# A change to a kernel

A Trainium2 kernel in raw Bass. Each change is traced through the code before it is run; then its result is given, and at the end why.

## The inputs

From the reference program:

~~~python
D_MODEL = 1024
BATCH = 1
SEQ = 256
DEPTH = 1
CONV_DIM = 512
CONV_WIDTH = 3
N_HEADS = 16
N_KV_HEADS = 4
HEAD_DIM = 64
GROUP = N_HEADS // N_KV_HEADS
CMP_LEN = 32
CMP_STRIDE = 16
CMP_HIDDEN = 256
SEL_LEN = 64
SEL_TOP = 16
WINDOW = 512
Q_BLOCK = 64
N_NSA_BRANCHES = 3
D_FF = -(-8 * D_MODEL // (3 * 256)) * 256
EPS = 1e-6
Q_COLS = N_HEADS * HEAD_DIM
KV_COLS = N_KV_HEADS * HEAD_DIM
IN_SIZES = (CONV_DIM, CONV_DIM, CONV_DIM, Q_COLS,
            KV_COLS, KV_COLS, KV_COLS, KV_COLS, KV_COLS, KV_COLS,
            N_NSA_BRANCHES * N_HEADS, D_MODEL, D_MODEL)
IN_COLS = sum(IN_SIZES)
MIX_WIDTH = D_MODEL
DA_HEADS = 4
DA_QK_DIM = 64
DA_V_DIM = 2 * DA_QK_DIM
DA_WIDTH = DA_HEADS * DA_V_DIM
GLA_HEADS = 4
GLA_V_DIM = 64
GLA_K_DIM = GLA_V_DIM // 2
GLA_WIDTH = GLA_HEADS * GLA_V_DIM
GLA_GATE_RANK = 16
GLA_GATE_NORM = 16.0
GLA_CHUNK = 64
POOL_WINDOWS = (2, 4, 8, 16)
POOL_GROUPS = 4
POOL_WIDTH = MIX_WIDTH - DA_WIDTH - GLA_WIDTH
DA_V_COLS = DA_WIDTH
def setup_inputs(seed=0):
    out = dict(first_inputs(seed))
    for name, value in second_inputs(seed + 1).items():
        if name != "x":
            out[name + "_2"] = value
    return out
def setup_inputs(seed=0):
    import zlib
    import numpy as np
    out = dict(_drawn_inputs(seed))
    spreads = {}
    factors = {'cmp_pos_k': 21.53, 'lambda_vecs_2': 4.532, 'gla_gate_b_2': 5.755}
    for name, (base, spread) in spreads.items():
        noise = np.random.default_rng([zlib.crc32(name.encode()), seed]).standard_normal(out[name].shape)
        drawn = base * np.exp(spread * noise) if base else spread * noise
        out[name] = jnp.asarray(drawn.astype(out[name].dtype))
    for name, factor in factors.items():
        out[name] = (out[name] * factor).astype(out[name].dtype)
    return out
~~~

## The kernel

This version passes the check below. Parts that the changes do not touch are left out, as marked.

~~~python
import math
import numpy as np
from contextlib import ExitStack
import concourse.bass as bass
from concourse import mybir
F32 = mybir.dt.float32
F32R = mybir.dt.float32r
I32 = mybir.dt.int32
BF16 = mybir.dt.bfloat16
ALU = mybir.AluOpType
ACT = mybir.ActivationFunctionType
AX = mybir.AxisListType
S = 256
# ... lines 14 to 16 left out
SLOT = 2048
NRAW, NSPL = 4, 3
NCH = 20
# ... lines 20 to 23 left out
        self.e, self.sem, self.n = e, sem, 0
# ... lines 25 to 32 left out
    def take(self, n, sem, value):
        if n in self.until:
            self.e.wait_ge(*self.until[n])
        self.until[n] = (sem, value)
def flatten(v):
    return v.rearrange("p a b -> p (a b)")
def halves(h):
    return slice(512 * h, 512 * h + 512)
def program(nc, A, out):
    with ExitStack() as ctx:
        def sb(name, shape, dt=F32):
            return ctx.enter_context(nc.sbuf_tensor(name, shape, dt))
        def sem(name):
            return ctx.enter_context(nc.semaphore("s_" + name))
# ... lines 47 to 49 left out
        AA = sb("AA", [128, NCH, 2, S], F32R)
        RAW = [sb(f"RAW{i}", [128, SLOT]) for i in range(NRAW)]
        HI = [sb(f"HI{i}", [128, SLOT], F32R) for i in range(NSPL)]
        LO = [sb(f"LO{i}", [128, SLOT], F32R) for i in range(NSPL)]
        QT = sb("QT", [128, 2, 4, S])
# ... lines 55 to 57 left out
        PT = sb("PT", [128, 2, 512])
# ... lines 59 to 62 left out
        TMP = sb("TMP", [128, 2, 512])
        ident = sb("ident", [128, 128])
# ... lines 65 to 70 left out
        W2K = sb("W2K", [128, 2, 128])
        W2V = sb("W2V", [128, 2, 64])
        HT = sb("HT", [128, 2, 2, 60])
        KC = sb("KC", [128, 2, 64])
        GATE = sb("GATE", [128, 2, 3, 16])
# ... lines 76 to 78 left out
        CST = sb("CST", [128, 512])
        OH = sb("OH", [33, 384])
        REL = sb("REL", [33, 4])
# ... lines 82 to 96 stand in the diff
        SCALED2 = [flatten(v[:, :, :]) for v in (PR, TMP)]
        SCRAP2 = flatten(PT[:, :, :])
        QK = flatten(SGC[:, :, :]).rearrange("p (t n) -> p t n", t=2)
        V2 = flatten(SGA[:, 0:4, :]).rearrange("p (t n) -> p t n", t=2)
        GQ, GK, LR, ONES = QT[:, 1, 0, :], QT[:, 1, 1, :], QT[:, 1, 2, :], QT[:, 1, 3, :]
# ... lines 102 to 114 left out
        POOLED = [CG[:, 1, :], flatten(LV[:, :, :])]
        MX = 8
        POOL_STEPS = 16
        x_in = [sem(f"x_in{i}") for i in range(4)]
        unit0_in, row_in = sem("unit0_in"), sem("row_in")
# ... lines 120 to 126 stand in the diff
        gate_sb = sem("gate_sb")
        gain2, final_x, normal_x, pool_step = sem("gain2"), sem("final_x"), sem("normal_x"), sem("pool_step")
        states0, scan_ones, lr_act = sem("states0"), sem("scan_ones"), sem("lr_act")
# ... lines 130 to 133 left out
        turn_pe, turn_hi, turn_lo = sem("turn_pe"), sem("turn_hi"), sem("turn_lo")
        keys_pe, keys_sb = sem("keys_pe"), sem("keys_sb")
# ... lines 136 to 145 stand in the diff
        weight_sb, pturn_pe, pturn_sb, o_pe = sem("weight_sb"), sem("pturn_pe"), sem("pturn_sb"), sem("o_pe")
        cg_pe, cg_sb, up_pe, up_sb, bg_pe, bg_sb = (sem(n) for n in ("cg_pe", "cg_sb", "up_pe", "up_sb", "bg_pe", "bg_sb"))
# ... lines 148 to 156 left out
        tm_pe, tm_sb, fm_pe, fm_sb = sem("tm_pe"), sem("tm_sb"), sem("fm_pe"), sem("fm_sb")
# ... lines 158 to 160 left out
        z_pe, z_mul, z_dve, z_act, soft_act = (sem(n) for n in ("z_pe", "z_mul", "z_dve", "z_act", "soft_act"))
# ... lines 162 to 169 left out
        units = []
        def cols(w, c0, n, done, value):
            units.append((w.rearrange("(t p) n -> p t n", p=128)[:, :, c0:c0 + n], w.shape[0] // 128, n, done, value))
        def wrows(w, k0, done, value):
            units.append((w.rearrange("(t p) n -> p t n", p=128)[:, k0:k0 + 2, :], 2, w.shape[1], done, value))
        def ffn_units(g, u, d, ff0, acc0):
            for lo, hi in ((0, 6), (6, 11)):
                for i in range(lo, hi):
                    cols(g, 256 * i, 256, fg_pe, ff0 + 2 * i + 2)
                    cols(u, 256 * i, 256, fu_pe, ff0 + 2 * i + 2)
                for i in range(lo, hi):
                    wrows(d, 2 * i, acc_pe, acc0 + (42 if i == 9 else 4 * i + 4))
        w1 = A["w_in"][0]
        QO, KO, GBO = 1536, 2560, 4096
        cols(w1, KO + 512, 256, keys_pe, 2)
# ... lines 185 to 198 stand in the diff
        for i in range(2):
            for o, done in ((512, cg_pe), (1024, up_pe), (0, bg_pe)):
                cols(w1, o + 256 * i, 256, done, 2 * i + 2)
        for i in range(4):
            cols(w1, GBO + 48 + 256 * i, 256, gate_pe, 2 * i + 2)
# ... lines 204 to 207 left out
        for i in range(4):
            cols(A["w_attn_out"][0], 256 * i, 256, mix_pe, 2 * i + 2)
        for i in range(4):
            wrows(A["w_o"][0], 2 * i, acc_pe, (4, 8, 14, 16)[i])
        ffn_units(A["w_gate"][0], A["w_up"][0], A["w_down"][0], 0, 16)
        w2in = A["w_in_2"][0]
# ... lines 214 to 220 stand in the diff
        cols(w2in, 2320, 256, tm_pe, 14)
        cols(w2in, 1280, 256, tm_pe, 16)
        cols(w2in, 2064, 256, tm_pe, 18)
        for i, value in ((3, 64), (0, 68), (1, 74), (2, 76)):
            wrows(A["w_out_2"][0], 2 * i, acc_pe, value)
        ffn_units(A["w_gate_2"][0], A["w_up_2"][0], A["w_down_2"][0], 22, 76)
        landed, total = [], [0] * NRAW
# ... lines 228 to 234 stand in the diff
        steps, ends = [], []
        for t in range(2):
            for c in range(2):
                steps += in_round(c, t, 0) + ([(None, 0, t, 0)] if c == 0 else []) + in_round(c, t, 1)
                ends.append(len(steps) - 1)
        NSTEP = len(steps)
        CMP = [s for s in range(NSTEP) if steps[s][0] is None]
        SCORE, OB = [B[2], B[3], B[4]], B[7]
        begins, score_no = [], []
        for s in range(NSTEP):
            if steps[s][0] is None or steps[s][1] % 2 == 0:
                begins.append(s)
            score_no.append(len(begins))
        FILL_AT = [2 if i % 4 == 0 else 1 for i in range(NSTEP + 2)]
# ... lines 249 to 256 stand in the diff
                return ring[i % size][:, :].rearrange("p (t j h d) -> p t j h d", h=2, j=2, d=64)[:, :, k, :, :]
            return ring[i % size][:, k * nk * n // 2:(k + 1) * nk * n // 2]
# ... lines 259 to 270 left out
        def _(e):
            for h in range(2):
                e.dma_start(X[:, 0, halves(h)], A["x"][0, 0:128, halves(h)]).then_inc(x_in[h], 16)
                if h == 0:
                    e.dma_start(GAIN[0:128:64, :], A["g_mix"][0, :].rearrange("(a n) -> a n", a=2)).then_inc(row_in, 16)
            for i, (src, nk, n, _, _) in enumerate(units):
                if i >= NRAW:
                    e.wait_ge(split_lo, 2 * (i - NRAW) + 2)
                dst = RAW[i % NRAW][:, 0:nk * n].rearrange("p (t n) -> p t n", t=nk)
                if i == 0:
                    e.dma_start(dst[:, 0:4, :], src[:, 0:4, :]).then_inc(unit0_in, 16)
                    e.dma_start(dst[:, 4:8, :], src[:, 4:8, :]).then_inc(raw_in[0], 16)
                    for h in range(2):
                        e.wait_ge(x_in[2 + h], 16)
                elif len(src.shape) == 4:
                    for h in range(2):
                        e.dma_start(dst[:, :, 128 * h:128 * h + 128], src[:, :, h, :]).then_inc(raw_in[i % NRAW], 16)
                else:
                    e.dma_start(dst, src).then_inc(raw_in[i % NRAW], 16)
# ... lines 290 to 295 left out
        def _(e):
            def gain(i, src):
                e.dma_start(GB[:, i, :], src.partition_broadcast(128)).then_inc(gain_in[i], 16)
            e.memset(ones[:, :], 1.0).then_inc(setup, 1)
            e.memset(ident[:, :], 0.0).then_inc(setup, 1)
# ... lines 301 to 304 left out
            def root(n, dst, src, k=2):
                e.wait_ge(mean_sb, n)
                e.tensor_tensor(dst, src, ROOT[:, 0:k], ALU.pow).then_inc(root_sb, 1)
            e.dma_start(VR[0:12, :], A["conv_w"][0].rearrange("k (c p) -> (k c) p", p=128)).then_inc(rows_in, 16)
            e.dma_start(VR[12:28, :], A["cmp_pos_k"][0].rearrange("(l a) d -> l (a d)", a=2)).then_inc(rows_in, 16)
            e.dma_start(VR[28:44, :], A["cmp_pos_v"][0].rearrange("(l a) d -> l (a d)", a=2)).then_inc(rows_in, 16)
            e.dma_start(VR[44:46, :], A["pool_scale_2"][0, :].rearrange("(c p) -> c p", p=128)).then_inc(rows_in, 16)
            e.dma_start(VR[46:47, :], A["gla_gate_b_2"]).then_inc(rows_in, 16)
            e.wait_ge(setup, HALF)
            root(1, ST[:, 6:8], ST[:, 4:6])
            for i, n in ((47, "q_norm_g_2"), (48, "k_norm_g_2"), (50, "gla_norm_g_2")):
                for a in range(2):
                    e.dma_start(VR[i:i + 1, 64 * a:64 * a + 64], A[n]).then_inc(rows_in, 16)
            e.dma_start(VR[49:50, :], A["da_subln_g_2"]).then_inc(rows_in, 16)
# ... lines 319 to 325 left out
                            pattern=[[-1, 128]], channel_multiplier=1).then_inc(setup, 1)
            e.memset(maskc[:, :, :], 0.0).then_inc(setup, 1)
# ... lines 328 to 334 stand in the diff
                e.dma_start(W2K[:, :, 64 * c:64 * c + 64], A["cmp_w2_k"][0].rearrange("(t p) n -> p t n", p=128)).then_inc(first_in, 16)
            e.dma_start(W2V[:, :, :], A["cmp_w2_v"][0].rearrange("(t p) n -> p t n", p=128)).then_inc(first_in, 16)
# ... lines 337 to 341 left out
            e.dma_start(OH[:, :], A["c_onehot"]).then_inc(first_in, 16)
            e.dma_start(REL[0:32, :], A["rel_bias_2"]).then_inc(first_in, 16)
            e.wait_ge(setup, GMASK)
# ... lines 345 to 351 stand in the diff
            e.wait_ge(setup, FAR)
            e.memset(hmask[:, :], 0.0).then_inc(setup, 1)
# ... lines 354 to 360 left out
            def gates(dst, first):
                for ch in range(8):
                    e.wait_ge(gate_tanh, first + ch + 1)
                    e.tensor_scalar(dst[:, ch, :], dst[:, ch, :], 0.5, 0.5, ALU.mult, ALU.add).then_inc(gate_sb, 1)
# ... lines 365 to 431 left out
        def _(e):
            own = Own(e, act_step)
            for h in range(2):
                e.dma_start(X[:, 1, halves(h)], A["x"][0, 128:256, halves(h)]).then_inc(x_in[2 + h], 16)
            def hi(i, k=None):
                for k in (0, 1) if k is None else (k,):
                    if i == 0 and k == 0:
                        e.wait_ge(unit0_in, 16)
                    elif k == 0 or i == 0:
                        e.wait_ge(raw_in[i % NRAW], landed[i])
                        if i >= NSPL:
                            e.wait_ge(units[i - NSPL][3], units[i - NSPL][4])
                    e.activation(pieces(HI, NSPL, i, k), pieces(RAW, NRAW, i, k), ACT.Copy).then_inc(split_hi, 1)
            def turned(n, bank, c0, t):
                e.wait_ge(turn_pe, n + 1 - 4 * (n >= 8))
                e.activation(AH[:, c0:c0 + 4, t * 128:t * 128 + 128], bank[:, :].rearrange("p (c q) -> p c q", c=4),
                             ACT.Copy).then_inc(turn_hi, 1)
# ... lines 449 to 457 left out
            for h in range(2):
                e.wait_ge(gained_sb, 2 + h)
                e.activation(TOK[:, 1, halves(h)], TOK[:, 1, halves(h)], ACT.Copy, scale=ST[:, 7:8]).then_inc(scaled_act, 1)
# ... lines 461 to 467 left out
            def keys(br, c):
                e.wait_ge(keys_pe, 2 * br + c + 1)
                e.activation(KT[:, br, c, :], B[c][:, 0:S], ACT.Copy).then_inc(keys_sb, 1)
            def values(br, t):
                e.wait_ge(vals_pe, 2 * br + t + 1)
                e.activation(VV[:, br, t, :], B[t][:, 0:256], ACT.Copy).then_inc(vals_sb, 1)
            keys(0, 0)
            hi(2, 0)
            keys(0, 1)
            hi(2, 1)
# ... lines 478 to 530 stand in the diff
                k, q = s % 2, s % 3
                e.wait_ge(most_sb, s + 1)
                if s >= 2:
# ... lines 534 to 544 left out
            def turned_weights(s):
                e.wait_ge(pturn_pe, s + 1)
                dst = PT[:, s % 2, :]
                if s in CMP:
                    dst = TMP[:, steps[s][2], :]
                elif s >= 2:
                    e.wait_ge(o_pe, s - 1)
                e.activation(dst, B[5 + s % 2][:, :], ACT.Copy).then_inc(pturn_sb, 1)
            def taken(n):
                e.wait_ge(o_pe, ends[n] + 1)
                d = slice(n // 2 * 128, n // 2 * 128 + 128)
                e.activation(AH[:, 12 + 4 * (n % 2):16 + 4 * (n % 2), d], OB[:, :].rearrange("p (c q) -> p c q", c=4),
                             ACT.Copy).then_inc(turn_hi, 1)
            def gates(dst, u, first):
                for i in range(4):
                    hi(u + i + 2)
                    for c in range(2):
                        ch = 2 * i + c
                        e.wait_ge(gate_pe, first + ch + 1)
                        e.activation(dst[:, ch, :], B[c][:, 0:S], ACT.Tanh, scale=0.5).then_inc(gate_tanh, 1)
# ... lines 565 to 685 left out
            def token_major(n, bank, dst, t):
                e.wait_ge(tm_pe, n)
                e.activation(dst, bank[:, 0:256], ACT.Copy, scale=ST[:, 28 + t:29 + t]).then_inc(tm_sb, 1)
            def qk_squares(part):
                for t in range(2):
                    e.wait_ge(tm_sb, 4 * part + 3 + t)
                    c = halves(part)
                    e.activation(SCALED2[t][:, c], QK[:, t, c], ACT.Square, scale=0.125).then_inc(qk_sq, 1)
            def qk_turned(part, dst, col):
                for t in range(2):
                    e.wait_ge(qkturn_pe, 2 * part + t + 1)
                    e.activation(dst[:, :, t * 128:t * 128 + 128], B[5 + t][:, :].rearrange("p (h q) -> p h q", h=4),
                                 ACT.Copy, scale=VT[:, col:col + 1]).then_inc(qkturn_sb, 1)
# ... lines 699 to 708 left out
            hi(U_TWO + 4)
            qk(2, (4, 1))
            spread(2)
            hi(U_TWO + 5)
# ... lines 713 to 719 stand in the diff
            hi(U_TWO + 6, 1)
            hi(U_TWO + 7)
# ... lines 722 to 729 left out
            def decays():
                e.wait_ge(scan_dve, 1)
                e.activation(E1, BB, ACT.Exp, scale=1.0 / 16).then_inc(decay_act, 1)
                e.activation(E2, BB, ACT.Exp, scale=-1.0 / 16).then_inc(decay_act, 1)
                e.wait_ge(scan_dve, 2)
                for c in range(4):
                    e.activation(KE[:, 64 * c:64 * c + 64], BB[:, 64 * c:64 * c + 64], ACT.Exp, bias=ST[:, 16 + c:17 + c],
                                 scale=-1.0 / 16).then_inc(decay_act, 1)
# ... lines 738 to 748 left out
            def second_turned(i):
# ... lines 750 to 752 left out
                e.activation(PT[:, i % 2, :], B[(5, 5, 6)[i]][:, :], ACT.Copy).then_inc(d_turn_sb, 1)
# ... lines 754 to 759 left out
            def mixed(n, pe, src, dst, col):
# ... lines 761 to 763 left out
                e.activation(dst, src, ACT.Copy, scale=VT[:, col:col + 1]).then_inc(mturn_hi, 1)
# ... lines 765 to 818 left out
        def _(e):
            own = Own(e, dve_step)
            def lo(i, k=None):
                for k in (0, 1) if k is None else (k,):
                    e.wait_ge(split_hi, 2 * i + k + 1)
                    e.tensor_tensor(pieces(LO, NSPL, i, k), pieces(RAW, NRAW, i, k), pieces(HI, NSPL, i, k),
                                    ALU.subtract).then_inc(split_lo, 1)
            def turned(n, bank, c0, t):
                e.wait_ge(turn_hi, n + 1)
                d = slice(t * 128, t * 128 + 128)
                e.tensor_tensor(AL[:, c0:c0 + 4, d], bank[:, :].rearrange("p (c q) -> p c q", c=4), AH[:, c0:c0 + 4, d],
                                ALU.subtract).then_inc(turn_lo, 1)
            def rsqrt(dst, ms, n):
# ... lines 832 to 834 left out
                for i in range(3):
# ... lines 836 to 840 left out
                    last = e.scalar_tensor_tensor(dst if i == 2 else y, t, 1.5, y, ALU.add, ALU.mult)
# ... lines 842 to 849 left out
            e.scalar_tensor_tensor(ST[:, 4:6], ST[:, 0:4:2], EPS, ST[:, 1:4:2], ALU.add, ALU.add).then_inc(mean_sb, 1)
# ... lines 851 to 865 left out
            def block_sums(kv, src, c):
# ... lines 867 to 870 left out
                for half in range(2):
                    for par in range(2):
                        s0 = B[c][half * 64:half * 64 + 64, par:S]
                        i0 = bass.AP(s0.tensor, s0.offset, [list(s0.ap[0]), [2, 16], [16, 15]])
                        pos = VT[par * 64:par * 64 + 64, 12 + 16 * kv:28 + 16 * kv]
                        x = e.tensor_tensor(xv[par * 64:par * 64 + 64, :, 2 * c + half, :], i0,
                                            pos.unsqueeze(2).to_broadcast([64, 16, 15]), ALU.add)
# ... lines 878 to 885 stand in the diff
            block_low(0, SGC)
            lo(3, 1)
            block_sums(1, SGA, 0)
            lo(4)
            block_sums(1, SGA, 1)
# ... lines 891 to 912 stand in the diff
                k, q = s % 2, s % 3
                br, g, t, h0 = steps[s]
                e.wait_ge(score_pe, score_no[s])
                if br is None:
# ... lines 917 to 921 left out
                    for c in range(2):
                        dst, src = compressed_scores(SCORE[q], pr, c)
# ... lines 924 to 930 left out
                    e.tensor_tensor(pr, pr, nm.unsqueeze(2).to_broadcast([128, 16, 32]), ALU.subtract).then_inc(most_sb, 1)
# ... lines 932 to 935 left out
            def weights(s):
# ... lines 937 to 939 left out
                gate = GATE[:, t, 0, :] if br is None else GATE[:, t, 1 + br, 4 * g + h0:4 * g + h0 + n]
# ... lines 941 to 953 left out
            def taken(n):
                e.wait_ge(turn_hi, 5 + n)
                d, c = slice(n // 2 * 128, n // 2 * 128 + 128), 12 + 4 * (n % 2)
                e.tensor_tensor(AL[:, c:c + 4, d], OB[:, :].rearrange("p (c q) -> p c q", c=4), AH[:, c:c + 4, d],
                                ALU.subtract).then_inc(turn_lo, 1)
# ... lines 959 to 1127 left out
            def feature_major(n, bank, dst, p=128, scale=1.0):
                e.wait_ge(fm_pe, n)
                e.scalar_tensor_tensor(dst, bank[0:p, 0:S], scale, RR[0:p, :], ALU.mult, ALU.mult).then_inc(fm_sb, 1)
# ... lines 1131 to 1284 left out
        def _(e):
            take = Banks(e).take
            def unit_ready(i, k):
                e.wait_ge(split_lo, 2 * i + k + 1)
            def chunks(nk, part):
                return range(nk) if part is None else range(part * nk // 2, (part + 1) * nk // 2)
            def stationary(i, c0, dst, ch, new, when=None, n=128):
                hi, lo, nk = view(HI, i), view(LO, i), units[i][1]
                heads = len(units[i][0].shape) == 4
                for t in range(nk):
                    if heads and t == 0:
                        unit_ready(i, c0 // 128)
                    elif new and t == 0:
                        unit_ready(i, 0 if when else 1)
                    elif new and when and t == nk // 2:
                        unit_ready(i, 1)
                    if when and t % (nk // 2) == 0:
                        e.wait_ge(when[0], when[1 + 2 * t // nk])
                    ah, al = AH[:, ch + t, :], AL[:, ch + t, :]
                    for k, (w, a) in enumerate(((hi, ah), (hi, al), (lo, ah))):
                        x = e.matmul(dst, w[:, t, c0:c0 + n], a, start=(t == 0 and k == 0),
                                     stop=(t == nk - 1 and k == 2))
                return x
            def both(i, c0, dst, ch, new, when=None, part=None):
                hi, lo, nk = view(HI, i), view(LO, i), units[i][1]
# ... lines 1310 to 1325 left out
            def moving(i, c0, n, dst, ch, tt, new, first=True, last=True, when=None, part=None):
                hi, lo, nk = view(HI, i), view(LO, i), units[i][1]
# ... lines 1328 to 1362 left out
            def keys(i, br, c):
                take(c, keys_sb, 2 * br + c + 1)
                stationary(i, 128 * c, B[c][:, 0:S], 0, c == 0).then_inc(keys_pe, 1)
            def values(i, br, t):
                take(t, vals_sb, 2 * br + t + 1)
                moving(i, 0, 256, B[t][:, 0:256], 0, t, t == 0).then_inc(vals_pe, 1)
# ... lines 1369 to 1393 left out
            e.transpose(B[5][:, 0:51], VR[0:51, :], ident[0:51, 0:51]).then_inc(rows_pe, 1)
            for kv in range(2):
# ... lines 1396 to 1446 stand in the diff
            def scores(s):
                br, g, t, h0 = steps[s]
                if br is None:
# ... lines 1450 to 1478 left out
            def outputs(s):
                k = s % 2
                br, g, t, h0 = steps[s]
                first, last = s == 0 or s - 1 in ends, s in ends
# ... lines 1483 to 1497 left out
                blocks = PT[:, k, :].rearrange("p (b a q) -> p a b q", a=2, q=128)
                for kb in range(t + 1):
                    for odd in range(2):
                        r = slice(64 * odd, 64 * odd + 64)
                        v = VV[:, br, kb, 64 * g:64 * g + 64]
                        if t == 0:
                            o, w = 256 * (g % 2), blocks[:, odd]
                            dst = OB[r, o:o + 256].rearrange("p (b q) -> p b q", b=2)
                        else:
                            o, w = 256 * (g % 2) + 64 * h0, PT[:, k, 256 * odd + 128 * kb:256 * odd + 128 * kb + 128]
                            dst = OB[r, o:o + 128]
# ... lines 1509 to 1600 left out
            def ffn(first, f0, resid0, n, nspread, targets, turns, begin):
                for i in range(11):
                    g, u = ffn_unit(first, "gate", i), ffn_unit(first, "up", i)
                    for c in range(2):
                        if i == 0:
                            both(g, 128 * c, B[c], 0, c == 0, (turn_lo, n + 2, n + 4) if c == 0 else None,
                                 part=1).then_inc(fg_pe, 1)
# ... lines 1608 to 1624 left out
            def spread(n, bank):
                e.wait_ge(diag_sb, 2 * n)
                take(bank, spread_sb, n)
                e.matmul(B[bank][:, 0:S], ones[:, :], PT[:, 0, 0:S], start=True, stop=True).then_inc(spread_pe, 1)
# ... lines 1629 to 1632 left out
            def qk_begun(t):
                take((1, 0)[t], tm_sb, t + 1)
                moving(U_TWO, 0, 256, B[(1, 0)[t]][:, 0:256], 0, t, t == 0, when=(turn_lo, 14, 16) if t == 0 else None, part=0)
            last_pair(U_WO + 2, acc_banks, 4, mix_lo, (6, 8), [TOK[:, t, :] for t in range(2)], 8, gate_begun(U_FF1, 0, 8))
            ffn(U_FF1, 0, 4, 8, 1, SCALED2, 12, qk_begun)
            def token_major(i, n, banks):
                for t in range(2):
# ... lines 1640 to 1649 stand in the diff
                w = 128 * (t + 1)
                for m in range(2):
# ... lines 1652 to 1658 left out
            def second_turn(i):
                bank = (5, 5, 6)[i]
# ... lines 1661 to 1665 left out
            def second_outputs(i):
                t, h0, n = SECOND[i]
                w, bank = 128 * (t + 1), (7, 4)[t]
# ... lines 1669 to 1684 left out
            for t in range(2):
                moving(U_TWO, 0, 256, B[(1, 0)[t]][:, 0:256], 0, t, t == 0, when=(turn_lo, 14, 16) if t == 0 else None,
                       part=1).then_inc(tm_pe, 1)
# ... lines 1688 to 1691 left out
            def qk_turn(part):
                for t in range(2):
                    e.wait_ge(qkn_sb, 2 * part + t + 1)
                    take(5 + t, qkturn_sb, 2 * part + t + 1)
                    for h in range(4):
                        o = 512 * part + 128 * h
# ... lines 1698 to 1709 stand in the diff
            second_scores(0)
            token_major(U_TWO + 6, 9, (0, 1))
            second_scores(1)
            token_major(U_TWO + 7, 11, (7, 4))
# ... lines 1714 to 1838 left out
~~~

## The check

Each version is built for the chip and then run in the instruction-level simulator with its race detector on. The run must end, and the outputs must be finite and agree with the reference within bounds. A version can fail by a data race, a semaphore race, a deadlock, NaN or inf, wrong values, a read of memory that it has not written, or a refusal by the build. The simulator fills memory that was never written with NaN and refuses most reads of bytes that still belong to an earlier tile.

## Change 1, to the kernel above

~~~diff
--- before.py
+++ after.py
@@ -82,15 +82,16 @@
         ones = sb("ones", [128, 128])
         RR = sb("RR", [128, S])
         LV = sb("LV", [128, 4, 64])
-        GW = sb("GW", [16, 128])
+        GW = sb("GW", [80, 128])
         PW = sb("PW", [128, 2, 64])
         ROOT = sb("ROOT", [128, 8])
         hmask = sb("hmask", [128, 256])
+        SUMS = sb("SUMS", [128, 64])
         B = [ctx.enter_context(nc.psum_tensor(f"B{i}", [128, 512], F32)) for i in range(8)]
         bias_rows = nc.dram_tensor("bias_rows", (4, 128, ROW), F32, kind="Internal").ap()
         AH, AL = AA[:, :, 0, :], AA[:, :, 1, :]
-        BLOCKS = [AA[:, 12 + 4 * kv:16 + 4 * kv, :, :].rearrange("p c a n -> p (c a n)").rearrange("p (a n) -> p a n", a=2)
-                  for kv in range(2)]
+        BLOCKS = [AA[:, 12 + 4 * kv:16 + 4 * kv, :, :].rearrange("p c a n -> p (c a n)")
+                  .rearrange("p (l a n) -> p l a n", a=2, n=64) for kv in range(2)]
         VB = SGA[:, 4:8, :]
         BI = QT[:, 0, :, :].rearrange("p a b -> p (a b)").rearrange("p (h k) -> p h k", h=4)
         G2 = flatten(SGA[:, 0:4, :])
@@ -120,7 +121,7 @@
         raw_in = [sem(f"raw_in{i}") for i in range(NRAW)]
         gain_in = [sem("gain0_in"), sem("gain1_in")]
         rows_in, first_in, second_in = sem("rows_in"), sem("first_in"), sem("second_in")
-        FIRST_IN, SECOND_IN = 80, 48
+        FIRST_IN, SECOND_IN = 80, 64
         bias_moved, out_done = sem("bias_moved"), sem("out_done")
         setup = sem("setup")
         ONE, IDENT, HALF, IDENTB, MASKF, MASKC, KC0, VB0, UP0, GMASK, FAR, HMASK = 1, 3, 4, 6, 8, 10, 11, 12, 13, 16, 17, 22
@@ -136,10 +137,10 @@
         vals_pe, vals_sb = sem("vals_pe"), sem("vals_sb")
         rows_pe, rows_sb = sem("rows_pe"), sem("rows_sb")
         block_pe, block_sb, block_hi, block_lo = sem("block_pe"), sem("block_sb"), sem("block_hi"), sem("block_lo")
-        gates_pe, gates_tanh, gturn_pe, gates_sb = sem("gates_pe"), sem("gates_tanh"), sem("gturn_pe"), sem("gates_sb")
+        gates_pe, gates_act, gturn_pe, gates_sb = sem("gates_pe"), sem("gates_act"), sem("gturn_pe"), sem("gates_sb")
         q_pe, q_sb = sem("q_pe"), sem("q_sb")
         hid_pe, hid_act, hid_dve = sem("hid_pe"), sem("hid_act"), sem("hid_dve")
-        hturn_pe, hturn_sb = sem("hturn_pe"), sem("hturn_sb")
+        hturn_pe, pads = sem("hturn_pe"), sem("pads")
         ck_pe, ck_sb, cv_pe, cv_sb = sem("ck_pe"), sem("ck_sb"), sem("cv_pe"), sem("cv_sb")
         rel_pe, rel_sb = sem("rel_pe"), sem("rel_sb")
         score_pe, masked_sb, most_sb, exp_sb = sem("score_pe"), sem("masked_sb"), sem("most_sb"), sem("exp_sb")
@@ -185,14 +186,16 @@
         cols(w1, KO, 256, block_pe, 2)
         cols(w1, KO + 256, 256, block_pe, 4)
         cols(w1, GBO, 48, gates_pe, 1)
+        U_Q, U_HID = (4, 7, 10, 11), (5, 8)
         for u in range(4):
             c, jj = u // 2, u % 2
             units.append((w1.rearrange("(t p) n -> p t n", p=128)[:, :, QO + 512 * c:QO + 512 * c + 512]
                           .rearrange("p t (h j) -> p t h j", h=2)[:, :, :, 128 * jj:128 * jj + 128], 8, 256, q_pe, 2 * u + 2))
-        for kv, n in enumerate(("cmp_w1_k", "cmp_w1_v")):
-            for i in range(2):
-                units.append((A[n][0].rearrange("(t p) n -> p t n", p=128)[:, 8 * i:8 * i + 8, :], 8, 256,
-                              hid_pe, 2 * kv + i + 1))
+            if u < 2:
+                n = ("cmp_w1_k", "cmp_w1_v")[u]
+                for i in range(2):
+                    units.append((A[n][0].rearrange("(t p) n -> p t n", p=128)[:, 8 * i:8 * i + 8, :], 8, 256, hid_pe,
+                                  2 * u + i + 1))
         cols(w1, KO + 768, 256, vals_pe, 2)
         cols(w1, KO + 1024, 256, keys_pe, 4)
         cols(w1, KO + 1280, 256, vals_pe, 4)
@@ -214,7 +217,7 @@
         for i, o in enumerate((0, 256, 512)):
             cols(w2in, o, 256, tm_pe, 2 * i + 2)
         cols(w2in, 768, 256, tm_pe, 8)
-        cols(w2in, 2048, 128, fm_pe, 1)
+        cols(w2in, 2048, 16, fm_pe, 1)
         cols(w2in, 1536, 256, fm_pe, 3)
         cols(w2in, 1792, 256, tm_pe, 10)
         cols(w2in, 1024, 256, tm_pe, 12)
@@ -228,7 +231,7 @@
         for i, unit in enumerate(units):
             total[i % NRAW] += 32 if len(unit[0].shape) == 4 else 16
             landed.append(total[i % NRAW])
-        U_KEYS, U_BLOCK, U_GATES, U_Q, U_HID, U_VALS = 0, 1, 3, 4, 8, 12
+        U_KEYS, U_BLOCK, U_GATES, U_VALS = 0, 1, 3, 12
         U_FILL, U_MIX, U_WO, U_FF1, U_TWO, U_OUT, U_FF2 = 13, 31, 35, 39, 72, 83, 87
         def in_round(c, t, br):
             return [(br, 2 * c + half, t, h0) for h0 in range(0, 4, 4 // (t + 1)) for half in range(2)]
@@ -249,8 +252,14 @@
         def view(ring, i):
             _, nk, n, _, _ = units[i]
             return ring[i % NSPL][:, 0:nk * n].rearrange("p (t n) -> p t n", t=nk)
+        def beside(i):
+            return HI[i % NSPL][:, 0:1024].rearrange("p (t a n) -> p t a n", a=2, n=64)
         def pieces(ring, size, i, k):
             src, nk, n, _, _ = units[i]
+            if n < 64:
+                if ring is RAW:
+                    return ring[i % size][:, 0:nk * n].rearrange("p (t n) -> p t n", t=nk)[:, 4 * k:4 * k + 4, :]
+                return beside(i)[:, 4 * k:4 * k + 4, (0 if ring is HI else 1), 0:n]
             if len(src.shape) == 4:
                 if ring is RAW:
                     return ring[i % size][:, :].rearrange("p (t h j d) -> p t j h d", h=2, j=2, d=64)[:, :, k, :, :]
@@ -328,7 +337,11 @@
             e.wait_ge(setup, 9)
             e.affine_select(out=maskc[:, :, :], in_=maskc[:, :, :], compare_op=ALU.is_ge, fill=NEG, base=-31,
                             pattern=[[128, 2], [-16, 32]], channel_multiplier=1).then_inc(setup, 1)
+            e.memset(GW[:, :], 0.0).then_inc(pads, 1)
+            e.tensor_tensor(SUMS[:, :], ident[:, 0:64], ident[:, 64:128], ALU.add).then_inc(pads, 1)
             e.memset(KC[:, :, :], 0.0).then_inc(setup, 1)
+            for kv in range(2):
+                e.memset(BLOCKS[kv][:, :, 0, 60:64].bitcast(F32), 0.0).then_inc(pads, 1)
             e.memset(VB, 0.0).then_inc(setup, 1)
             e.memset(UP[:, :, 0:2], 0.0).then_inc(setup, 1)
             for c in range(2):
@@ -345,7 +358,9 @@
             e.memset(REL[32:33, :], NEG).then_inc(setup, 1)
             e.dma_start(LV[:, :, :], A["lambda_vecs_2"][0].rearrange("a d -> (a d)").partition_broadcast(128)
                         .rearrange("p (a d) -> p a d", a=4)).then_inc(second_in, 16)
-            e.dma_start(GW[:, :], A["gla_gate_w_2"][0]).then_inc(second_in, 16)
+            e.wait_ge(pads, 1)
+            for r in (0, 64):
+                e.dma_start(GW[r:r + 16, :], A["gla_gate_w_2"][0]).then_inc(second_in, 16)
             e.dma_start(PW[:, :, :], A["pool_w_2"][0].rearrange("(c a) i o -> (a i) c o", a=2)).then_inc(second_in, 16)
             gain(0, A["g_final"])
             gain(1, A["g_ffn"][0, :])
@@ -478,53 +493,67 @@
             hi(3)
             def block_high(kv, src):
                 e.wait_ge(block_sb, 2 * kv + 2)
-                e.activation(BLOCKS[kv][:, 0, 0:960], flatten(src[:, 0:4, :])[:, 0:960], ACT.Copy).then_inc(block_hi, 1)
+                e.activation(BLOCKS[kv][:, :, 0, 0:60], flatten(src[:, 0:4, :])[:, 0:960].rearrange("p (l n) -> p l n", n=60),
+                             ACT.Copy).then_inc(block_hi, 1)
             block_high(0, SGC)
             hi(4)
             block_high(1, SGA)
             hi(5)
             e.wait_ge(gates_pe, 1)
-            e.activation(TMP[0:48, 0, 0:S], B[2][0:48, 0:S], ACT.Tanh, scale=0.5).then_inc(gates_tanh, 1)
-            for u in range(4):
-                c, jj = u // 2, u % 2
-                if u > 0:
-                    hi(U_Q + u + 2)
-                for k in range(2):
-                    if u == 0:
-                        hi(U_Q + 2, k)
-                    e.wait_ge(q_pe, 2 * u + k + 1)
-                    e.activation(QT[:, c, 2 * jj + k, :], B[k][:, 0:S], ACT.Copy, scale=0.125).then_inc(q_sb, 1)
-            for kv in range(2):
-                hi(U_HID + 2 * kv + 2)
-                hi(U_HID + 2 * kv + 3)
-                hid = TMP[0:60, kv, 0:256]
+            e.activation(TMP[0:112, 0, 0:S], B[2][0:112, 0:S], ACT.Copy).then_inc(gates_act, 1)
+            def queries(u, k):
+                e.wait_ge(q_pe, 2 * u + k + 1)
+                e.activation(QT[:, u // 2, 2 * (u % 2) + k, :], B[k][:, 0:S], ACT.Copy, scale=0.125).then_inc(q_sb, 1)
+            def hidden(kv):
                 e.wait_ge(hid_pe, 2 * kv + 2)
-                if kv == 0:
-                    e.wait_ge(gturn_pe, 1)
-                e.activation(hid, B[kv][0:60, 0:256], ACT.Square).then_inc(hid_act, 1)
+                e.activation(TMP[0:124, kv, 0:256], B[3 + kv][0:124, 0:256], ACT.Copy).then_inc(hid_act, 1)
+            def hidden_square(kv):
+                e.wait_ge(hturn_pe, kv + 1)
+                e.activation(TMP[:, kv, 256:376], B[5 + kv][:, 0:120], ACT.Square).then_inc(hid_act, 1)
+            def hidden_tanh(kv):
                 e.wait_ge(hid_dve, 2 * kv + 1)
-                e.activation(hid, hid, ACT.Tanh, scale=math.sqrt(2.0 / math.pi)).then_inc(hid_act, 1)
-            def turned_hidden(kv):
-                e.wait_ge(hturn_pe, kv + 1)
-                e.activation(HT[:, kv, :, :], B[5 + kv][:, 0:120].rearrange("p (c n) -> p c n", c=2), ACT.Copy,
-                             scale=0.5).then_inc(hturn_sb, 1)
-            turned_hidden(0)
-            hi(U_VALS + 2)
-            values(0, 0)
-            turned_hidden(1)
-            values(0, 1)
+                e.activation(TMP[:, kv, 256:376], TMP[:, kv, 256:376], ACT.Tanh,
+                             scale=math.sqrt(2.0 / math.pi)).then_inc(hid_act, 1)
+            hi(6, 0)
+            queries(0, 0)
+            hi(6, 1)
+            e.wait_ge(gturn_pe, 1)
+            e.activation(GATE[:, :, :, :].rearrange("p t c h -> p (t c h)"), B[6][:, 0:96], ACT.Tanh, scale=0.5).then_inc(gates_act, 1)
+            queries(0, 1)
+            hi(7)
+            hi(8)
+            hidden(0)
+            hi(9)
+            queries(1, 0)
+            hidden_square(0)
+            queries(1, 1)
+            hidden_tanh(0)
+            hi(10)
+            hi(11)
+            hidden(1)
+            hi(12)
+            queries(2, 0)
+            hidden_square(1)
+            queries(2, 1)
+            hidden_tanh(1)
+            hi(13)
+            queries(3, 0)
             e.wait_ge(ck_pe, 1)
             e.wait_ge(setup, KC0)
             for half in range(2):
                 r = slice(64 * half, 64 * half + 64)
                 e.activation(KC[r, :, 32 * half:32 * half + 15],
-                             B[0][r, 0:60].rearrange("p (c h n) -> p c h n", c=2, h=2)[:, :, half, :],
-                             ACT.Copy).then_inc(ck_sb, 1)
+                             B[2][r, 0:60].rearrange("p (c h n) -> p c h n", c=2, h=2)[:, :, half, :], ACT.Copy,
+                             scale=0.5).then_inc(ck_sb, 1)
+            queries(3, 1)
+            hi(U_VALS + 2)
             e.wait_ge(cv_pe, 1)
             e.wait_ge(setup, VB0)
             for j in range(4):
                 e.activation(VB[32 * j:32 * j + 15, :, 64 * j:64 * j + 64],
-                             B[1][0:15, 0:256].rearrange("p (g d) -> p g d", g=4), ACT.Copy).then_inc(cv_sb, 1)
+                             B[7][0:15, 0:256].rearrange("p (g d) -> p g d", g=4), ACT.Copy, scale=0.5).then_inc(cv_sb, 1)
+            values(0, 0)
+            values(0, 1)
             e.wait_ge(rel_pe, 1)
             e.activation(OH[0:4, :], B[0][0:4, 0:ROW], ACT.Copy).then_inc(rel_sb, 1)
             def exponents(s):
@@ -713,7 +742,7 @@
             qk(3, (2, 3))
             qk_squares(1)
             e.wait_ge(fm_pe, 1)
-            e.activation(LR[0:16, :], B[0][0:16, 0:S], ACT.Copy).then_inc(lr_act, 1)
+            e.activation(LR[0:80, :], B[0][0:80, 0:S], ACT.Copy).then_inc(lr_act, 1)
             hi(U_TWO + 6, 0)
             e.wait_ge(scales_sb, 1)
             qk_turned(0, QT2, 47)
@@ -878,8 +907,8 @@
                 x.then_inc(block_sb, 1)
             def block_low(kv, src):
                 e.wait_ge(block_hi, kv + 1)
-                e.tensor_tensor(BLOCKS[kv][:, 1, 0:960], flatten(src[:, 0:4, :])[:, 0:960], BLOCKS[kv][:, 0, 0:960],
-                                ALU.subtract).then_inc(block_lo, 1)
+                e.tensor_tensor(BLOCKS[kv][:, :, 1, 0:60], flatten(src[:, 0:4, :])[:, 0:960].rearrange("p (l n) -> p l n", n=60),
+                                BLOCKS[kv][:, :, 0, 0:60], ALU.subtract).then_inc(block_lo, 1)
             block_sums(0, SGC, 0)
             lo(3, 0)
             block_sums(0, SGC, 1)
@@ -891,22 +920,26 @@
             block_low(1, SGA)
             lo(5)
             lo(6)
-            e.wait_ge(gturn_pe, 1)
-            e.tensor_scalar(GATE[:, :, :, :].rearrange("p t c h -> p (t c h)"), B[6][:, 0:96], 0.5, 0.5, ALU.mult,
-                            ALU.add).then_inc(gates_sb, 1)
             lo(7)
+            e.wait_ge(gates_act, 2)
+            gate = GATE[:, :, :, :].rearrange("p t c h -> p (t c h)")
+            e.tensor_scalar(gate, gate, 0.5, 0.5, ALU.mult, ALU.add).then_inc(gates_sb, 1)
             lo(8)
             lo(9)
-            for kv in range(2):
-                lo(U_HID + 2 * kv + 2)
-                lo(U_HID + 2 * kv + 3)
-                hid, x = TMP[0:60, kv, 0:256], B[kv][0:60, 0:256]
-                e.wait_ge(hid_act, 2 * kv + 1)
+            def hidden(kv):
+                hid, x = TMP[:, kv, 256:376], B[5 + kv][:, 0:120]
+                e.wait_ge(hid_act, 3 * kv + 2)
                 own.step(e.tensor_scalar(hid, hid, 0.044715, 1.0, ALU.mult, ALU.add))
                 own.wait()
                 e.tensor_tensor(hid, hid, x, ALU.mult).then_inc(hid_dve, 1)
-                e.wait_ge(hid_act, 2 * kv + 2)
-                e.scalar_tensor_tensor(hid, hid, 1.0, x, ALU.add, ALU.mult).then_inc(hid_dve, 1)
+                e.wait_ge(hid_act, 3 * kv + 3)
+                e.scalar_tensor_tensor(flatten(HT[:, kv, :, :]), hid, 1.0, x, ALU.add, ALU.mult).then_inc(hid_dve, 1)
+            hidden(0)
+            lo(10)
+            lo(11)
+            lo(12)
+            hidden(1)
+            lo(13)
             lo(U_VALS + 2)
             e.wait_ge(gates_sb, 1)
             def most(s):
@@ -1396,51 +1429,78 @@
                 for c in range(2):
                     take(c, block_sb, 2 * kv + c + 1)
                     stationary(U_BLOCK + kv, 128 * c, B[c][:, 0:S], 0, c == 0).then_inc(block_pe, 1)
-            take(2, gates_tanh, 1)
-            stationary(U_GATES, 0, B[2][0:48, 0:S], 0, True, n=48).then_inc(gates_pe, 1)
-            for u in range(4):
-                for k in range(2):
-                    take(k, q_sb, 2 * u + k + 1)
-                    stationary(U_Q + u, 128 * k, B[k][:, 0:S], 0, True).then_inc(q_pe, 1)
-                if u == 0:
-                    e.wait_ge(gates_tanh, 1)
-                    take(6, gates_sb, 1)
-                    for t in range(2):
-                        x = e.transpose(B[6][:, 48 * t:48 * t + 48], TMP[0:48, 0, 128 * t:128 * t + 128], ident[0:48, 0:48])
-                    x.then_inc(gturn_pe, 1)
-            for kv in range(2):
-                hi, lo = BLOCKS[kv][:, 0, :], BLOCKS[kv][:, 1, :]
-                take(kv, hid_dve, 2 * kv + 2)
+            def narrow(i, n, dst):
+                unit_ready(i, 1)
+                w = beside(i).rearrange("p t a n -> p t (a n)")
+                for t in range(8):
+                    if t > 0:
+                        e.matmul(dst[0:n, 0:S], w[:, t - 1, 0:n], AL[:, t - 1, :], start=False, stop=False)
+                    if t == 7:
+                        e.matmul(dst[0:n, 0:S], w[:, t, 0:n], AL[:, t, :], start=False, stop=False)
+                    x = e.matmul(dst[0:64 + n, 0:S], w[:, t, 0:64 + n], AH[:, t, :], start=(t == 0), stop=(t == 7))
+                return x
+            take(2, gates_act, 1)
+            narrow(U_GATES, 48, B[2]).then_inc(gates_pe, 1)
+            def queries(u, k):
+                take(k, q_sb, 2 * u + k + 1)
+                stationary(U_Q[u], 128 * k, B[k][:, 0:S], 0, True).then_inc(q_pe, 1)
+            def hidden(kv):
                 e.wait_ge(block_lo, kv + 1)
+                take(3 + kv, hid_act, 3 * kv + 1)
+                blocks = BLOCKS[kv].rearrange("p l a n -> p l (a n)")
                 for half in range(2):
-                    i = U_HID + 2 * kv + half
+                    i = U_HID[kv] + half
                     unit_ready(i, 1)
                     wh, wl = view(HI, i), view(LO, i)
                     for t in range(8):
-                        c = slice(60 * (8 * half + t), 60 * (8 * half + t) + 60)
-                        for k, (a, w) in enumerate(((hi, wh), (hi, wl), (lo, wh))):
-                            x = e.matmul(B[kv][0:60, 0:256], a[:, c], w[:, t, :], start=(half == 0 and t == 0 and k == 0),
-                                         stop=(half == 1 and t == 7 and k == 2))
+                        l, last = 8 * half + t, half == 1 and t == 7
+                        if not last:
+                            e.matmul(B[3 + kv][0:124, 0:256], blocks[:, l, 0:124], wh[:, t, :], start=(l == 0), stop=False)
+                        x = e.matmul(B[3 + kv][0:60, 0:256], blocks[:, l, 0:60], wl[:, t, :], start=False, stop=False)
+                        if last:
+                            x = e.matmul(B[3 + kv][0:124, 0:256], blocks[:, l, 0:124], wh[:, t, :], start=False, stop=True)
                     x.then_inc(hid_pe, 1)
-            for kv in range(2):
-                e.wait_ge(hid_dve, 2 * kv + 2)
-                take(5 + kv, hturn_sb, kv + 1)
+            def summed_turn(dst, src, n, columns):
+                return e.matmul(dst, src[0:64 + n, columns], SUMS[0:64 + n, 0:n], start=True, stop=True)
+            def hidden_turn(kv):
+                e.wait_ge(hid_act, 3 * kv + 1)
+                take(5 + kv, hid_dve, 2 * kv + 2)
                 for c in range(2):
-                    x = e.transpose(B[5 + kv][:, 60 * c:60 * c + 60], TMP[0:60, kv, 128 * c:128 * c + 128], ident[0:60, 0:60])
+                    x = summed_turn(B[5 + kv][:, 60 * c:60 * c + 60], TMP[:, kv, :], 60, slice(128 * c, 128 * c + 128))
                 x.then_inc(hturn_pe, 1)
-                values(U_VALS, 0, kv)
-            e.wait_ge(hturn_sb, 2)
+            queries(0, 0)
+            e.wait_ge(gates_act, 1)
+            e.wait_ge(pads, 4)
+            take(6, gates_act, 2)
+            for t in range(2):
+                x = summed_turn(B[6][:, 48 * t:48 * t + 48], TMP[:, 0, :], 48, slice(128 * t, 128 * t + 128))
+            x.then_inc(gturn_pe, 1)
+            queries(0, 1)
+            hidden(0)
+            queries(1, 0)
+            hidden_turn(0)
+            queries(1, 1)
+            hidden(1)
+            queries(2, 0)
+            hidden_turn(1)
+            queries(2, 1)
+            e.wait_ge(hid_dve, 2)
             e.wait_ge(first_in, FIRST_IN)
-            take(0, ck_sb, 2)
+            take(2, ck_sb, 2)
             for c in range(2):
-                x = e.matmul(B[0][:, 0:60], W2K[:, c, :], HT[:, 0, c, :], start=(c == 0), stop=(c == 1))
+                x = e.matmul(B[2][:, 0:60], W2K[:, c, :], HT[:, 0, c, :], start=(c == 0), stop=(c == 1))
             x.then_inc(ck_pe, 1)
-            take(1, cv_sb, 4)
+            queries(3, 0)
+            e.wait_ge(hid_dve, 4)
+            take(7, cv_sb, 4)
             for g in range(4):
                 for c in range(2):
-                    x = e.matmul(B[1][0:15, 64 * g:64 * g + 64], HT[:, 1, c, 15 * g:15 * g + 15], W2V[:, c, :],
+                    x = e.matmul(B[7][0:15, 64 * g:64 * g + 64], HT[:, 1, c, 15 * g:15 * g + 15], W2V[:, c, :],
                                  start=(c == 0), stop=(c == 1))
             x.then_inc(cv_pe, 1)
+            queries(3, 1)
+            for t in range(2):
+                values(U_VALS, 0, t)
             e.wait_ge(setup, FAR)
             take(0, rel_sb, 1)
             e.matmul(B[0][0:4, 0:ROW], REL[:, :], OH[:, :], start=True, stop=True).then_inc(rel_pe, 1)
@@ -1640,10 +1700,7 @@
                     take(banks[t], tm_sb, n + t)
                     moving(i, 0, 256, B[banks[t]][:, 0:256], 0, t, t == 0).then_inc(tm_pe, 1)
             def feature_major(i, c, n, bank, p=128):
-                if n > 1:
-                    take(bank, fm_sb, n - 1)
-                else:
-                    take(bank, lr_act, 1)
+                take(bank, fm_sb, n - 1)
                 stationary(i, 128 * c, B[bank][:, 0:S], 0, c == 0).then_inc(fm_pe, 1)
             def second_scores(i):
                 t, h0, n = SECOND[i]
@@ -1698,12 +1755,13 @@
                         x = e.transpose(B[5 + t][:, 128 * h:128 * h + 128], QK[:, t, o:o + 128], ident[:, :])
                     x.then_inc(qkturn_pe, 1)
             qk_turn(0)
-            feature_major(U_TWO + 4, 0, 1, 0)
+            take(0, lr_act, 1)
+            narrow(U_TWO + 4, 16, B[0]).then_inc(fm_pe, 1)
             feature_major(U_TWO + 5, 0, 2, 4)
             e.wait_ge(second_in, SECOND_IN)
             e.wait_ge(lr_act, 1)
             take(1, z_mul, 1)
-            e.matmul(B[1][:, 0:S], GW[:, :], LR[0:16, :], start=True, stop=True).then_inc(z_pe, 1)
+            e.matmul(B[1][:, 0:S], GW[:, :], LR[0:80, :], start=True, stop=True).then_inc(z_pe, 1)
             qk_turn(1)
             feature_major(U_TWO + 5, 1, 3, 7)
             e.wait_ge(qkturn_sb, 4)
~~~

### Trace

1. Hunks in order.
- GW grows to 80 rows, SUMS [128,64] is new, and BLOCKS becomes [p, l=16, a=2, n=64].
- SECOND_IN goes from 48 to 64. Semaphores gates_act and pads replace gates_tanh and hturn_sb.
- Units are reordered: U_Q=(4,7,10,11), U_HID=(5,8). The gate-rank unit narrows from 128 to 16 columns.
- `beside` puts hi and lo of a narrow unit into one HI slot.
- Pool adds the GW memset, SUMS and two BLOCKS memsets, and a second GW DMA.
- ACT, DVE and PE: gates, queries, hidden layer and compressed keys/values are rewritten over B[0] to B[7], TMP and HT. LR becomes 80 rows. `narrow` replaces two `stationary` calls.

2. Unit numbers. Keys are 0, block 1 and 2, gates 3. The loop then gives u=0: Q 4, hidden 5,6; u=1: Q 7, hidden 8,9; u=2: 10; u=3: 11; values 12. That matches U_Q, U_HID and U_VALS. Done values are q_pe 2u+2 and hid_pe 2u+i+1, both in PE order.

3. DMA counts. second_in receives LV 16, GW 32 and PW 16, which is 64. `e.wait_ge(pads, 1)` holds both GW DMAs behind the memset's completion, so the zeros cannot land over the weights.

4. Does `narrow` read bytes nobody wrote? For unit 3 it reads w[:, t, 0:112]. Columns 0:48 come from `hi(3)`, 64:112 from `lo(3)` through the LO branch of `beside`. Columns 48:64 are stale. The slot is 3%3=0, where unit 0 wrote all 2048 elements, so they are finite. Unit 76 has slot 1, where unit 73 (8x256) also filled everything. The stale rows are killed later: SUMS rows 48..63 have ones only in columns 48..63, while `SUMS[0:64 + n, 0:n]` takes 0:48. For n=16, GW rows 16..63 are zero. Finite times zero is zero.

5. Overwriting the slot. `hi(3)` waits keys_pe 2 before touching slot 0, and `lo(3)` waits split_hi, so both follow PE's last read of unit 0. Unit 6 reuses the slot only after gates_pe 1, and PE had waited unit_ready(3,1), so DVE's writes to HI are complete too. LO slot 0 is simply idle.

6. Terms in `narrow`. t=0: AH with 112 rows, start. t=1: AL of 0, then AH of 1. t=7: AL of 6, AL of 7, then AH of 7 with stop. Rows 0:48 get hi*AH and hi*AL, rows 64:112 get lo*AH. The first matmul covers every quadrant the later ones write, and only it has start, so nothing is cleared mid-group. The sum is complete.

7. Hidden matmuls. Blocks l,0:124 hold hi in 0:60, pad 60:64, lo in 64:124. l=0 starts; for l=15 the wl product comes first and the 124-row product closes with stop. All three terms occur for each l, halves 0 and 1. The pads are written by `e.memset(BLOCKS[kv][:, :, 0, 60:64].bitcast(F32), 0.0)`, pads 3 and 4; PE executes `e.wait_ge(pads, 4)` before hidden(0). ACT's block_high and Pool's memset are unordered, but 0:60 and 60:64 share no byte. SUMS is pads 2, and its read of ident follows `e.wait_ge(setup, 9)`.

8. Is a zero stored through an F32 view legal as an F32R operand? Zero has the same bits under any rounding. The Trainium skill does not say whether a builder checks the producer's dtype, so some doubt about refusal stays.

9. Turns. out[j,n] = sum over p of TMP[p,j]*SUMS[p,n], with ones at p=n and p=64+n, hence row n plus row 64+n. TMP rows 0:124 (or 0:112) are all written by the Copy. For gates the output is 48t columns of B[6], giving GATE's (t c h) order; ACT takes tanh(0.5x), DVE after gates_act 2 makes 0.5*tanh+0.5. The value is the sigmoid as before.

10. Gelu. ACT squares B[5+kv], DVE forms (0.044715x²+1)x, ACT takes tanh, DVE writes (tanh+1)x to HT. The missing 0.5 appears as `scale=0.5` in both the KC and VB copies. hid_act is 1,2,3 for kv=0 and 4,5,6 for kv=1, agreeing with 3kv+1, +2, +3. The in-place DVE pair has own.step/own.wait, and tanh waits hid_dve 2kv+1.

11. Deadlock walk.
- First: ACT hi(5), gates copy (act 1), hi(6,0), q_pe 1, hi(6,1), gturn_pe 1. PE queries(0,0) needs split_lo 9 from lo(4), already queued; the turn needs gates_act 1. DVE lo(6) needs hi(6,1), which needs only q_pe 1. No cycle.
- Then ACT hi(7) needs q_pe 2, hi(8) hid_pe 1, hidden(0) hid_pe 2; PE hidden(0) needs split_lo 12 and 14, from lo(5) and lo(6).
- Middle: PE queries(1,0) needs lo(7); hidden_turn(0) needs hid_act 1; queries(1,1) waits q_sb 2. DVE hidden(0) follows lo(9), and hi(9) precedes hidden_square(0) on ACT. hi(10), after tanh(0), feeds lo(10), after DVE hidden(0). PE hidden(1) needs lo(9) only, so hi(11) (hid_pe 3) and hi(12) (hid_pe 4) pass.
- Last: queries(2,0) needs lo(10). DVE does lo(11), lo(12), hidden(1). hi(13) waits q_pe 6, hi(14) q_pe 8. ck waits hid_dve 2; cv waits hid_dve 4, which needs tanh(1), before hi(13). PE queries(3,1) waits q_sb 6, done. ACT's waits ck_pe and q_pe 8 are then met. RAW refills trail by four units and all those lo calls precede. It runs out without a cycle.

12. Banks. B[6] turn(1) waits gates_act 2; B[2] for ck waits gates_act 1; values on B[0], B[1] wait q_sb 7 and 8. B[3], B[4] were copied out before hturn. B[5], B[6] are released by hid_dve 4, which PE waits on. B[7] is read by ACT before its later pturn copies, whose pturn_sb precedes PE outputs. The take lines of scores and outputs are left out, but the PT data wait covers the B[7] read.

13. TMP reuse. ACT hidden(0) overwrites the gate rows after its own wait on gturn_pe 1. The 256:376 columns are last read by DVE before hid_dve 4, and the CMP copies come after pturn_pe. Earlier users of TMP are not printed.

14. LR. ACT copies B[0][0:80] under fm_pe 1, all rows written by `narrow`; PE waits lr_act 1 and SECOND_IN. Rows 0:16 and 64:80 meet the same GW weights, so hi and lo sum correctly. Rows 16:80 of QT[:,1,2] are newly overwritten; their other users at that time are left out.

15. SUMS adds 256 bytes per partition; GW's columns do not change. The total cannot be formed.

16. Weighing: waits, counts, group terms and factors agree. The riskiest new access is the 124-wide read of BLOCKS across Pool's pads, closed by `e.wait_ge(pads, 4)`; next the stale columns in `beside`, closed by full earlier slots and zero weights. Residual doubt is a builder rule on the F32 view and the unseen uses of TMP and QT. The forecast is that the version should pass.

Verdict before the run: it passes the check (chance of passing: 83 in 100).

### Result

The version passed the check. It also gave the right result on a Trainium2 chip.

## Why change 1 passed

A near version failed with a data race:

~~~text
PsumBankConflict: PSUM bank conflict (core 0): PE WRITE(B6) and the earlier PE WRITE(B6) both use PSUM bank 6, partitions 0-31, and nothing orders them: the earlier instruction is PE instruction #228 and engine PE is only synchronized with PE instructions through #203. PSUM collision: two Tensor Engine matmuls from different row tiles (stationary operands at SBUF partitions 0 and 64, tiling mode 64x128) write the same PSUM bank quadrant (partitions 0-127 and 0-127) without ordering. The PE array runs different row tiles of one tiling mode concurrently; on trn2 this is NRT error 1004 (PSUM_COLLISION) at 4 or more fp32 columns per matmul and silently wrong sums at 1-2 columns.
[cut]
~~~

From that version to this one (the hunks that bear on the fault; 3 others are left out):

~~~diff
--- before.py
+++ after.py
@@ -87,4 +87,5 @@
         ROOT = sb("ROOT", [128, 8])
         hmask = sb("hmask", [128, 256])
+        SUMS = sb("SUMS", [128, 64])
         B = [ctx.enter_context(nc.psum_tensor(f"B{i}", [128, 512], F32)) for i in range(8)]
         bias_rows = nc.dram_tensor("bias_rows", (4, 128, ROW), F32, kind="Internal").ap()
@@ -337,4 +338,6 @@
             e.affine_select(out=maskc[:, :, :], in_=maskc[:, :, :], compare_op=ALU.is_ge, fill=NEG, base=-31,
                             pattern=[[128, 2], [-16, 32]], channel_multiplier=1).then_inc(setup, 1)
+            e.memset(GW[:, :], 0.0).then_inc(pads, 1)
+            e.tensor_tensor(SUMS[:, :], ident[:, 0:64], ident[:, 64:128], ALU.add).then_inc(pads, 1)
             e.memset(KC[:, :, :], 0.0).then_inc(setup, 1)
             for kv in range(2):
@@ -356,4 +359,5 @@
             e.dma_start(LV[:, :, :], A["lambda_vecs_2"][0].rearrange("a d -> (a d)").partition_broadcast(128)
                         .rearrange("p (a d) -> p a d", a=4)).then_inc(second_in, 16)
+            e.wait_ge(pads, 1)
             for r in (0, 64):
                 e.dma_start(GW[r:r + 16, :], A["gla_gate_w_2"][0]).then_inc(second_in, 16)
@@ -497,7 +501,5 @@
             hi(5)
             e.wait_ge(gates_pe, 1)
-            for part in range(2):
-                r = slice(64 * part, 64 * part + 48)
-                e.activation(TMP[r, 0, 0:S], B[2][r, 0:S], ACT.Copy).then_inc(gates_act, 1)
+            e.activation(TMP[0:112, 0, 0:S], B[2][0:112, 0:S], ACT.Copy).then_inc(gates_act, 1)
             def queries(u, k):
                 e.wait_ge(q_pe, 2 * u + k + 1)
@@ -741,6 +743,5 @@
             qk_squares(1)
             e.wait_ge(fm_pe, 1)
-            for r in (0, 64):
-                e.activation(LR[r:r + 16, :], B[0][r:r + 16, 0:S], ACT.Copy).then_inc(lr_act, 1)
+            e.activation(LR[0:80, :], B[0][0:80, 0:S], ACT.Copy).then_inc(lr_act, 1)
             hi(U_TWO + 6, 0)
             e.wait_ge(scales_sb, 1)
@@ -1462,8 +1462,5 @@
                     x.then_inc(hid_pe, 1)
             def summed_turn(dst, src, n, columns):
-                for part in range(2):
-                    r = slice(64 * part, 64 * part + n)
-                    x = e.matmul(dst, src[r, columns], ident[r, r], start=(part == 0), stop=(part == 1))
-                return x
+                return e.matmul(dst, src[0:64 + n, columns], SUMS[0:64 + n, 0:n], start=True, stop=True)
             def hidden_turn(kv):
                 e.wait_ge(hid_act, 3 * kv + 1)
@@ -1473,6 +1470,7 @@
                 x.then_inc(hturn_pe, 1)
             queries(0, 0)
-            e.wait_ge(gates_act, 2)
-            take(6, gates_act, 3)
+            e.wait_ge(gates_act, 1)
+            e.wait_ge(pads, 4)
+            take(6, gates_act, 2)
             for t in range(2):
                 x = summed_turn(B[6][:, 48 * t:48 * t + 48], TMP[:, 0, :], 48, slice(128 * t, 128 * t + 128))
@@ -1758,13 +1756,11 @@
                     x.then_inc(qkturn_pe, 1)
             qk_turn(0)
-            take(0, lr_act, 2)
+            take(0, lr_act, 1)
             narrow(U_TWO + 4, 16, B[0]).then_inc(fm_pe, 1)
             feature_major(U_TWO + 5, 0, 2, 4)
             e.wait_ge(second_in, SECOND_IN)
-            e.wait_ge(lr_act, 2)
+            e.wait_ge(lr_act, 1)
             take(1, z_mul, 1)
-            for r in (0, 64):
-                x = e.matmul(B[1][:, 0:S], GW[r:r + 16, :], LR[r:r + 16, :], start=(r == 0), stop=(r == 64))
-            x.then_inc(z_pe, 1)
+            e.matmul(B[1][:, 0:S], GW[:, :], LR[0:80, :], start=True, stop=True).then_inc(z_pe, 1)
             qk_turn(1)
             feature_major(U_TWO + 5, 1, 3, 7)
~~~

The easiest place to break was the fold of each packed product: rows `0:n` hold the hi part and rows 64 up hold the lo part, and both must be added. The near version did it with two matmuls, `for part in range(2)` over `slice(64 * part, 64 * part + n)`, whose operands start at partitions 0 and 64, into one destination. The message reports that pattern: row tiles 0 and 64, mode 64x128, both writing B6, nothing ordering them. It does not name the source lines. The pair is likely the two parts of one `summed_turn` call, from the gates or from `hidden_turn(1)`.

The rule comes from the message and from the Trainium skill's PSUM page: different row tiles of one tiling mode must not write one bank and quadrant at the same time.

Here `src[0:64 + n, columns]` against `SUMS[0:64 + n, 0:n]` is one matmul over 112 or 124 rows, so the sum happens inside the array. The z product had the same split and is now one 80-row matmul; whether its old form conflicts was not run. The merge makes the gap rows count. For the gates, `SUMS` is zero there in the columns used; for the hidden layer the pads are zero. For z, the `GW` memset supplies zeros, and `e.wait_ge(pads, 1)` keeps them ahead of the weight DMAs. `e.wait_ge(pads, 4)` orders PE behind `SUMS` and the pads.

The trace in hindsight. The forecast was right. Steps 4, 7 and 9 decided it: finite stale columns meeting zero weights, the pads behind `pads` 4, and row n plus row 64+n summed in one product. The trace never asked which row tiles the new matmuls occupy, the danger that the near version met, so its reasons cover only part of the risk. The result settles the doubt in step 8: the build accepted the zeros written through `.bitcast(F32)`. Steps 12, 13 and 14 rested partly on left-out lines, for the later takes and for other uses of TMP and QT.

To carry over. When a change packs two partial products at partitions 0 and 64 and adds them in PSUM, check that the add is one matmul spanning both row ranges, not two from different row tiles of one tiling mode into one bank and quadrant with nothing ordering them. Then check that the gap rows are finite in one operand and zero in the other.
